# A change to a kernel

A Trainium2 kernel in Tile. Each change is traced through the code before it is run; then its result is given, and at the end why.

## The inputs

From the reference program:

~~~python
D_MODEL = 1024
BATCH = 1
SEQ = 1024
DEPTH = 1
DEC_BATCH = 1
DEC_SEQ = 1024
PAST_LEN = 128
HEAD_DIM = 64
N_HEADS_A = D_MODEL // (2 * HEAD_DIM)
N_HEADS_B = D_MODEL // (2 * HEAD_DIM)
N_KV_B = N_HEADS_B // 4
WIDTH_A = N_HEADS_A * HEAD_DIM
WIDTH_B = N_HEADS_B * HEAD_DIM
MIX_WIDTH = WIDTH_A + WIDTH_B
KV_WIDTH_B = N_KV_B * HEAD_DIM
IN_COLS = 3 * WIDTH_A + WIDTH_B + 2 * KV_WIDTH_B
IN_SPLITS = (WIDTH_A, 2 * WIDTH_A, 3 * WIDTH_A, 3 * WIDTH_A + WIDTH_B, 3 * WIDTH_A + WIDTH_B + KV_WIDTH_B)
DILATED_PATTERNS = ((128, 1), (512, 4), (2048, 16))
N_MEM = 256
N_HEADS_MEM = 4
HEAD_DIM_MEM = D_MODEL // N_HEADS_MEM
D_FF = 2816
CONV_W = 3
GRID_W = 64
ROPE_THETA = 10000.0
Q_BLOCK = 128
LN_EPS = 1e-5
RMS_EPS = 1e-6
kernel_name = 'hybrid_dilated_axial_gqa_encoder'
_first_inputs = setup_inputs
_narrow_inputs = setup_inputs
~~~

The reference program's inputs, by name, type and shape:

~~~text
x_prompt: float32 [1, 1024, 1024]
x_sample: float32 [1, 1024, 1024]
mem_prompt: float32 [1, 256, 1024]
mem_sample: float32 [1, 256, 1024]
w_in: float32 [1, 1024, 2304]
q_norm_g: float32 [1, 64]
k_norm_g: float32 [1, 64]
out_norm_a: float32 [1, 512]
out_norm_b: float32 [1, 512]
w_o: float32 [1, 1024, 1024]
ln1_g: float32 [1, 1024]
ln1_b: float32 [1, 1024]
wc_q: float32 [1, 1024, 1024]
wc_k: float32 [1, 1024, 1024]
wc_v: float32 [1, 1024, 1024]
wc_o: float32 [1, 1024, 1024]
ln2_g: float32 [1, 1024]
ln2_b: float32 [1, 1024]
w_up: float32 [1, 1024, 5632]
conv_w: float32 [1, 3, 2816]
conv_b: float32 [1, 2816]
w_down: float32 [1, 2816, 1024]
ln3_g: float32 [1, 1024]
ln3_b: float32 [1, 1024]
~~~

## The kernel

This version passes the check below. Parts that the changes do not touch are left out, as marked.

~~~python
import itertools
import math
from contextlib import ExitStack
import numpy as np
import concourse.bass as bass
import concourse.tile as tile
from concourse import mybir
F32 = mybir.dt.float32
F32R = mybir.dt.float32r
AF = mybir.ActivationFunctionType
ALU = mybir.AluOpType
X = mybir.AxisListType.X
D = 1024
T = 1024
NT = 8
NMEM = 256
DFF = 2816
NFF = DFF // 128
ALPHA = 2.0 ** 0.25
# ... lines 20 to 26 left out
def shape_constants():
    f = np.float32
    pos = np.arange(T)
# ... lines 30 to 38 left out
    ident = np.eye(128, dtype=f)
# ... lines 40 to 43 left out
    phase = phase.reshape(2, 128, 256).transpose(1, 0, 2)
    band = np.zeros((128, 3, 256), f)
    for j, (i, t0) in enumerate(((0, 0), (1, 64), (7, 768))):
        tq = 128 * i + np.arange(128)[:, None]
        m, rl = np.divmod(np.arange(256)[None, :], 64)
        r, l = np.divmod(rl, 16)
        tk = t0 + 64 * m + 4 * l + r
        band[:, j] = np.where(np.abs(tq - tk) <= 64, f(0), f(BIG))
    return {
        "tabs": np.ascontiguousarray(tabs.reshape(NT, 128, 8, 64).transpose(1, 0, 2, 3)),
        "ident": ident,
        "phase": np.ascontiguousarray(phase),
        "band": np.ascontiguousarray(band),
    }
def bcast_rows(ap, n):
    return bass.AP(tensor=ap.tensor, offset=ap.offset, ap=[[0, 128], [1, n]])
class Trunk:
    def __init__(self, ctx, tc, a, taps=None):
        self.ctx, self.tc, self.nc, self.a = ctx, tc, tc.nc, a
        self.taps = taps or {}
        nc = self.nc
        P = lambda name, bufs=1, **k: ctx.enter_context(tc.tile_pool(name=name, bufs=bufs, **k))
        self.dram = P("dram", 1, space=bass.MemoryType.DRAM)
        self.const = P("const")
        self.resid = P("resid", 2, side="right")
        self.raw = P("raw", 3, side="right")
        self.small = P("small", 4, side="right")
        self.psum = P("psum", 2, space=bass.MemoryType.PSUM)
        self.flip = 0
    def pA(self):
        return self.psum.tile([128, 1024], F32, name="pS")
    def pT(self):
        return self.psum.tile([128, 512], F32, name="pT")
    def pO(self):
        return self.psum.tile([128, 512], F32, name="pO")
    def pB(self):
        self.flip ^= 1
        return self.pT() if self.flip else self.pO()
    def copy(self, out, in_, scale=None):
        if scale is None:
            self.nc.scalar.activation(out, in_, AF.Copy)
        else:
            self.nc.scalar.activation(out, in_, AF.Copy, scale=scale)
    def split(self, hi, lo, src):
        self.copy(hi, src)
        self.dve_mark = self.nc.vector.tensor_sub(lo, src, hi.bitcast(F32))
    def wsplit(self, hi, lo, raw, act=False, dve=False):
        nc = self.nc
        if act:
            self.copy(hi, raw)
        else:
            nc.gpsimd.tensor_scalar(hi, raw, 1.0, 0.0, op0=ALU.mult, op1=ALU.add)
        return (nc.vector if dve else nc.gpsimd).tensor_sub(lo, raw, hi.bitcast(F32))
    def mm3(self, out, sh, sl, mh, ml, start, stop):
        mm = self.nc.tensor.matmul
        mm(out, sh, mh, start=start, stop=False)
        mm(out, sh, ml, start=False, stop=False)
        mm(out, sl, mh, start=False, stop=stop)
    def dma(self, out, in_, more=False):
        with ExitStack() as es:
            for i in ([self.sp_last] if self.sp_last else []) + ([self.hold.pop(0)] if self.hold and not more else []):
                es.enter_context(self.tc.issue_after(i.ins))
            self.sp_last = self.nc.sync.dma_start(out, in_)
    def rpow(self, out, ms, _=None):
        self.nc.gpsimd.tensor_tensor(out, ms, self.neghalf[:, :1].to_broadcast(list(ms.shape)), op=ALU.pow)
    def constants(self):
        nc, a, const = self.nc, self.a, self.const
        self.ident = const.tile([128, 128], F32, name="ident")
        nc.scalar.dma_start(self.ident, a["ident"])
        self.neghalf = const.tile([128, 1], F32, name="neghalf")
        nc.vector.memset(self.neghalf, -0.5)
    def conv_constants(self):
        nc, a, const = self.nc, self.a, self.const
        cw = const.tile([128, 128], F32, name="cw")
        nc.vector.memset(cw, 0.0)
        for j in range(3):
            nc.sync.dma_start(cw[j * NFF:(j + 1) * NFF], a["conv_w"][0, j].rearrange("(f c) -> f c", c=128))
        nc.sync.dma_start(cw[3 * NFF:4 * NFF], a["conv_b"][0].rearrange("(f c) -> f c", c=128))
        p = self.pB()
        nc.tensor.transpose(p[:, :128], cw, self.ident)
        self.cwt = const.tile([128, 4, NFF], F32, name="cwt")
        nc.vector.tensor_copy(self.cwt.rearrange("p j f -> p (j f)"), p[:, :4 * NFF])
    def mem_in(self, xl):
        nc, a = self.nc, self.a
        mm = [self.resid.tile([128, 2, 2, 2, 512], F32R, name="mT", tag="res") for _ in range(2)]
        self.mT = mT = [mm[i // 2][:, i % 2] for i in range(4)]
        for i in range(4):
            m = xl.tile([128, 2, 512], F32, name="xt")
            nc.sync.dma_start(m, a["memT"][:, 2 * i:2 * i + 2])
            self.split(mT[i][:, :, 0], mT[i][:, :, 1], m)
    def cross_prep(self, G, U):
        nc, a, tc = self.nc, self.a, self.tc
        with ExitStack() as es:
            P = lambda name, bufs, side="left": es.enter_context(
                tc.tile_pool(name=name, bufs=bufs, side=side, reuse_waits="tile"))
            ev = P("cev", 8)
            wp = [P(f"cwp{i}", 1) for i in range(4)]
            kp = P("ckt", 6)
# ... lines 142 to 144 left out
            def colblock(w, dt):
                r = self.raw.tile([128, 8, 128], F32, name="raw")
                nc.sync.dma_start(r, a[w][0].rearrange("(k p) c -> p k c", p=128)[:, :, dt * 128:(dt + 1) * 128])
                return r
            def proj(w, dt, scale):
                r = colblock(w, dt)
                t = next(wp).tile([128, 2, 8, 128], F32R, name="wcs")
                self.wsplit(t[:, 0], t[:, 1], r)
                p = self.pB()
                for k in range(8):
                    mk = mT[k // 2]
                    self.mm3(p, t[:, 0, k], t[:, 1, k], mk[:, k % 2, 0], mk[:, k % 2, 1], k == 0, k == 7)
                o = kp.tile([128, 2, 512], F32R, name="kvT")
                self.copy(o[:, 0], p, scale)
                nc.vector.scalar_tensor_tensor(o[:, 1], p, scale, o[:, 0].bitcast(F32),
                                               op0=ALU.mult, op1=ALU.subtract)
                return o
            for h in range(4):
                kt, wq = [], []
                for d in range(2):
                    dt = 2 * h + d
                    kt.append(proj("wc_k", dt, -0.0625))
                    r = self.raw.tile([128, D], F32, name="raw")
                    self.marks.append(nc.sync.dma_start(r, a["wc_qT"][dt * 128:(dt + 1) * 128]))
                    t = next(wp).tile([128, 2, 1024], F32R, name="wcs")
                    self.split(t[:, 0], t[:, 1], r)
                    wq.append(t)
                for k in range(8):
                    p = self.pB()
                    c = slice(k * 128, k * 128 + 128)
                    for d in range(2):
                        self.mm3(p, wq[d][:, 0, c], wq[d][:, 1, c], kt[d][:, 0], kt[d][:, 1], d == 0, d == 1)
                    o = ev.tile([128, 512], F32, name="gev", tag="cev")
                    if k % 2:
                        self.copy(o, p)
                    else:
                        nc.vector.tensor_copy(o, p)
                    cs = slice((h % 2) * 256, (h % 2) * 256 + 256)
                    for g in range(2):
                        nc.sync.dma_start(G[g][h // 2, k, :, cs], o[:, g * 256:(g + 1) * 256])
            for h in range(4):
                vt, wo = [], []
                for d in range(2):
                    dt = 2 * h + d
                    vt.append(proj("wc_v", dt, 1.0))
                    r = self.raw.tile([128, D], F32, name="raw")
                    self.marks.append(nc.sync.dma_start(r, a["wc_o"][0, dt * 128:(dt + 1) * 128]))
                    t = next(wp).tile([128, 2, 1024], F32R, name="wcs")
                    self.wsplit(t[:, 0], t[:, 1], r)
                    wo.append(t)
                for g in range(2):
                    for mt in range(2):
                        c = slice(g * 256 + mt * 128, g * 256 + mt * 128 + 128)
                        for n in range(2):
                            ns = slice(n * 512, n * 512 + 512)
                            p = self.pB()
                            for d in range(2):
                                self.mm3(p, vt[d][:, 0, c], vt[d][:, 1, c],
                                         wo[d][:, 0, ns], wo[d][:, 1, ns], d == 0, d == 1)
                            o = ev.tile([128, 512], F32, name="uev", tag="cev")
                            if n:
                                self.copy(o, p)
                            else:
                                nc.vector.tensor_copy(o, p)
                            self.last_out = nc.sync.dma_start(U[g][n, h * 2 + mt], o)
    def transpose_to(self, t8, k0, src, n):
        nc = self.nc
        p = self.pA()
        for k in range(n):
            nc.tensor.transpose(p[:, k * 128:(k + 1) * 128], src[:, k * 128:(k + 1) * 128], self.ident)
        v = p[:, :n * 128].rearrange("p (k c) -> p k c", k=n)
        self.split(t8[:, 0, k0:k0 + n], t8[:, 1, k0:k0 + n], v)
    def wload(self, src, n=512, fast=0, kps=range(4), after=None, tiles=None):
        out = []
        for kp in kps:
            r = self.raw.tile([128, 2, n], F32, name="raw")
            with self.tc.issue_after(after.ins) if after else ExitStack():
                self.w_dma = self.nc.sync.dma_start(r, src(kp))
            t = tiles[kp] if tiles else self.wts.tile([128, 2, 2, n], F32R, name="wts")
            self.wsplit(t[:, :, 0], t[:, :, 1], r, fast > 0, fast > 1 or (fast == 1 and kp % 2 == 0))
            out.append(t)
        return out
    def gemm(self, out, t8, w, ks=range(8)):
        for k in ks:
            wk = w[k // 2]
            self.mm3(out, t8[:, 0, k], t8[:, 1, k], wk[:, k % 2, 0], wk[:, k % 2, 1], k == 0, k == 7)
    def phase_in(self, g, S, tabd):
# ... lines 232 to 234 left out
        es = ExitStack()
        P = lambda name, bufs=1, side="right": es.enter_context(
            self.tc.tile_pool(name=name, bufs=bufs, side=side, reuse_waits="tile"))
        xl, tabp, wk, vs, t1p = P("xl", 2, "left"), P("tabs"), P("rope", 2), P("vs", 3), P("t1p", 4)
        xT = []
        def x_in(ct):
            xt = xl.tile([128, 8, 128], F32, name="xt")
            t8 = self.t8.tile([128, 2, 8, 128], F32R, name="t8")
            n = 2 if g == 0 and ct == 0 else 1
            for j in range(n):
                k = slice(j * 8 // n, (j + 1) * 8 // n)
                nc.sync.dma_start(xt[:, k], xd[ct, :, k])
                if g == 0 and ct in (1, 3):
                    self.wsplit(t8[:, 0, k], t8[:, 1, k], xt[:, k])
                else:
                    self.split(t8[:, 0, k], t8[:, 1, k], xt[:, k])
            xT.append(t8)
        tabs = tabp.tile([128, NT, 8, 64], F32, name="tabs")
        def load_tabs():
# ... lines 254 to 256 left out
            with self.tc.issue_after(self.w_dma.ins):
                for j in range(0, NT, 2):
                    nc.sync.dma_start(tabs[:, j:j + 2], a["tabs"][:, j:j + 2])
            for q, gn in ((0, "q_norm_g"), (1, "k_norm_g")):
# ... lines 261 to 263 left out
                nc.gpsimd.tensor_mul(c, c, gt[:, None, :].to_broadcast([128, NT, 64]))
                sv = s.rearrange("p t (a b e) -> p t a b e", a=2, b=2)
                gv = gt.rearrange("p (a b e) -> p a b e", a=2, b=2)
                for aa in range(2):
                    for b in range(2):
                        nc.gpsimd.tensor_mul(sv[:, :, aa, b], sv[:, :, aa, b],
                                             gv[:, None, aa, 1 - b].to_broadcast([128, NT, 16]))
            nc.sync.dma_start(tabd, tabs)
        def rope(p, nh, ct, tab, half):
            nb = 64 // (2 * half)
            pv = p.rearrange("p (h b s e) -> p h b s e", h=nh, b=nb, s=2)
            t1 = t1p.tile([128, 512], F32, name="t1")[:, :nh * 64]
            t2 = wk.tile([128, 512], F32, name="t2")[:, :nh * 64]
# ... lines 277 to 279 left out
            tv = t2.rearrange("p (h b s e) -> p h b s e", h=nh, b=nb, s=2)
# ... lines 281 to 287 left out
        def headnorm(p, t1, nh):
            sq = wk.tile([128, 512], F32, name="t2")[:, :nh * 64]
# ... lines 290 to 294 left out
            tv = t1.rearrange("p (h e) -> p h e", h=nh)
            nc.gpsimd.tensor_mul(tv, tv, ss[:, :, None].to_broadcast([128, nh, 64]))
        def va_out(p, ct):
            v = t1p.tile([128, 512], F32, name="t1")
# ... lines 299 to 306 left out
        def qk_out(t1, n, dst, ct, perm):
# ... lines 308 to 312 left out
            if perm:
                p = p.rearrange("p (k l r) -> p k l r", l=16, r=4)
                hi, lo = [v[:, l].rearrange("p k (m r l) -> p (k m) l r", m=2, r=4) for l in range(2)]
            else:
                p = p.rearrange("p (k c) -> p k c", k=n)
                hi, lo = v[:, 0], v[:, 1]
# ... lines 319 to 321 left out
        todo = []
        for ch in range(5):
# ... lines 324 to 329 left out
            first = []
            if ch == 0:
# ... lines 332 to 339 left out
                if g == 0:
                    first = [self.pB() for _ in range(4)]
# ... lines 342 to 345 left out
                w4 = self.resid.tile([128, 4, 2, 2, 256], F32R, name="res")
# ... lines 347 to 349 left out
            for ct in range(NT):
# ... lines 351 to 361 left out
                elif ch == 3:
                    t1 = rope(p, 8, ct, 4, 16)
                    headnorm(p, t1, 8)
                    todo.append((t1, 4, S["qb"], ct, False))
                else:
                    t1 = rope(p[:, :128], 2, ct, 6, 16)
# ... lines 368 to 380 left out
    def attention(self, g, S):
        nc, a = self.nc, self.a
        es = ExitStack()
        P = lambda name, bufs=1: es.enter_context(
            self.tc.tile_pool(name=name, bufs=bufs, reuse_waits="tile"))
# ... lines 386 to 406 left out
        gain = {}
        def gain_loads():
            for nme in ("out_norm_a", "out_norm_b"):
                gain[nme] = gn.tile([128, 512], F32, name=nme)
                self.dma(gain[nme], bcast_rows(a[nme], 512))
        o1s = self.resid.tile([128, 8, 512], F32, name="res")
        o2s = self.resid.tile([128, 8, 512], F32, name="res")
# ... lines 414 to 434 left out
        def a_loads(h):
# ... lines 436 to 444 left out
            hs = slice(h * 64, h * 64 + 128)
# ... lines 446 to 452 left out
        def a_unit(h, kind, u):
            e = {}
            def qk():
# ... lines 456 to 472 left out
                for n in range(4):
                    i = 4 * u + n
                    m = phase[:, i % 2] if kind == 0 else band[:, 0 if i == 0 else (2 if i == 7 else 1)]
                    nc.vector.tensor_tensor_reduce(out=s[:, n], in0=p[:, n * 256:(n + 1) * 256], in1=m,
                                                   scale=1.0, scalar=3.0e38, op0=ALU.add, op1=ALU.min,
# ... lines 478 to 482 left out
            def tp():
                s = e["s"]
                pt = e["pt"] = ptp.tile([128, 4, 2, 128], F32, name="pta", tag="pt")
                for half in range(2):
                    p = self.pT()
                    for c in range(4):
                        nc.tensor.transpose(p[:, c * 128:(c + 1) * 128],
                                            s[:, half * 2 + c // 2, (c % 2) * 128:(c % 2) * 128 + 128], self.ident)
                    o = pt[:, 2 * half:2 * half + 2].rearrange("p a b c -> p (a b c)")
                    if half:
                        nc.vector.tensor_copy(o, p)
                    else:
                        self.copy(o, p)
            def pv1():
                pt = e["pt"]
                po = self.pO()
                hs = slice((h % 2) * 64, (h % 2) * 64 + 64)
                for n in range(4):
                    i = 4 * u + n
                    for j in range(2):
                        if kind == 0:
                            v = hd[h]["v1"][:, 2 * (i // 2) + j, hs]
                        else:
                            v = hd[h]["v2"][:, 7 + j if i == 0 else (9 + j if i == 7 else i - 1 + j), hs]
                        nc.tensor.matmul(po[:, n * 64:(n + 1) * 64], pt[:, n, j], v, start=j == 0, stop=j == 1)
                dst = o1s if kind == 0 else o2s
                nc.vector.tensor_copy(dst[:, 4 * u:4 * u + 4, h * 64:(h + 1) * 64],
                                      po[:, :256].rearrange("p (t e) -> p t e", t=4))
            def pv2():
                pass
            return qk, tp, pv1, pv2
        cmb = {}
        def combine_head():
            o1v = S["o1"].rearrange("(l r) c -> l r c", r=4)
            s1v = S["s1"].rearrange("(l r) c -> l r c", r=4)
# ... lines 518 to 521 left out
            nc.sync.dma_start(st1n.rearrange("p t s h -> p t (s h)"), S["s1"].rearrange("(t p) c -> p t c", p=128))
# ... lines 523 to 534 left out
        def rmsnorm(o, gn):
            self.rmsnorm(o, gn, nm.tile([128, 512], F32, name="rsq"), sm.tile([128, 1], F32, name="rss"))
        def combine(ct):
            o1 = nm.tile([128, 512], F32, name="o1n")
            nc.sync.dma_start(o1, S["o1"][ct * 128:(ct + 1) * 128])
            v1_ = o1.rearrange("p (h e) -> p h e", h=8)
            v2_ = o2s[:, ct].rearrange("p (h e) -> p h e", h=8)
            with self.tc.issue_after(self.pool_mark.ins), self.tc.issue_after(self.dve_mark.ins):
                combine_rows(ct, o1, v1_, v2_)
        def combine_rows(ct, o1, v1_, v2_):
            nc.gpsimd.tensor_mul(v1_, v1_, cmb["w1"][:, ct, :, None].to_broadcast([128, 8, 64]))
            nc.vector.tensor_mul(v2_, v2_, cmb["w2"][:, ct, :, None].to_broadcast([128, 8, 64]))
            nc.gpsimd.tensor_add(o2s[:, ct], o2s[:, ct], o1)
            rmsnorm(o2s[:, ct], gain["out_norm_a"])
        bd = {}
        def b_loads(kv):
            if kv == 0:
                bd["v"] = slot(v2p).tile([128, 8, 2, 128], F32R, name="v2")
                self.dma(bd["v"].bitcast(F32), S["vb"].rearrange("(t p) h u e -> p t h (u e)", p=128))
                bd["ob"] = self.resid.tile([128, 8, 512], F32, name="res")
            bd["ks", kv] = k_load(S["kb"], kv)
        def b_q(h):
            bd["qs", h] = q_load(S["qb"], h)
        def b_unit(cp, h, cc):
            ct = 2 * cp + cc
            key = (cp, h)
            def qk():
# ... lines 562 to 564 left out
                p = self.pA()
                for n in range(2):
                    ns = slice(n * 512, n * 512 + 512)
                    for hl in range(2):
                        nc.tensor.matmul(p[:, ns], q[:, ct * 128:(ct + 1) * 128], ks[:, hl, ns],
# ... lines 570 to 573 left out
                nc.scalar.activation(s, p, AF.Exp, bias=mn, scale=-1.0, accum_out=bd["den", key][:, cc:cc + 1])
            def tp():
                s = bd.pop(("s", ct, h))
                if cc == 0:
                    bd["pt", key] = [ptp.tile([128, 8, 2, 128], F32R, name="ptb", tag="pt") for _ in range(2)]
                hi, lo = bd["pt", key]
                for half in range(2):
                    p = self.pT()
                    for c in range(4):
                        k = half * 4 + c
                        nc.tensor.transpose(p[:, c * 128:(c + 1) * 128], s[:, k * 128:(k + 1) * 128], self.ident)
                    kk = slice(half * 4, half * 4 + 4)
                    psplit(hi[:, kk, cc], lo[:, kk, cc], p, half == 1 and (cp, h) < (3, 5))
            def pv1():
                if cc == 0:
                    return
                hl = bd.pop(("pt", key))
                po = self.pO()
# ... lines 592 to 596 left out
                self.copy(ot[:64, 1], po[64:, :256])
                nc.vector.tensor_add(ot[:64, 0], po[:64, :256], ot[:64, 1])
            def pv2():
                if cc == 0:
                    return
                ot = bd.pop(("ot", key))
                rd = sm.tile([128, 2], F32, name="rd")
                nc.vector.reciprocal(rd, bd.pop(("den", key)))
                po = self.pO()
                for c in range(2):
                    nc.tensor.transpose(po[:, c * 64:(c + 1) * 64], ot[:64, 0, c * 128:(c + 1) * 128], self.ident[:64, :64])
                ob = bd["ob"]
                nc.vector.tensor_mul(ob[:, 2 * cp:2 * cp + 2, h * 64:(h + 1) * 64],
                                     po[:, :128].rearrange("p (t e) -> p t e", t=2),
                                     rd[:, :, None].to_broadcast([128, 2, 64]))
                if h == 7 and cp < 3:
                    for c in range(2):
                        rmsnorm(ob[:, 2 * cp + c], gain["out_norm_b"])
            return qk, tp, pv1, pv2
        units, hooks = [], {}
        def at(i, f, *args):
            hooks.setdefault(i, []).append((f, args))
# ... lines 619 to 628 left out
        for ct in range(NT):
# ... lines 630 to 634 left out
        for i in range(n + 4):
            for f, args in hooks.get(i, []):
                f(*args)
# ... lines 638 to 645 left out
        es.close()
        return o2s, bd["ob"]
    def rmsnorm(self, o, gn, sq, ss):
        nc = self.nc
        nc.scalar.activation(sq, o, AF.Square, accum_out=ss)
        nc.vector.tensor_scalar(ss, ss, 1.0 / 512, RMS_EPS, op0=ALU.mult, op1=ALU.add)
        self.rpow(ss, ss)
        nc.vector.scalar_tensor_tensor(o, o, ss, gn, op0=ALU.mult, op1=ALU.mult)
    def ln_load(self, i):
        nc, a = self.nc, self.a
        g = self.lnp.tile([128, D], F32, name="lng")
        b = self.lnp.tile([128, D], F32, name="lnb")
        nc.sync.dma_start(g, bcast_rows(a[f"ln{i}_g"], D))
        nc.sync.dma_start(b, bcast_rows(a[f"ln{i}_b"], D))
        return g, b
    def layernorm(self, y, gb, cut=0):
        nc = self.nc
        mv = self.small.tile([128, 2], F32, name="bmv")
        rs = self.small.tile([128, 2], F32, name="brs")
        st = self.small.tile([128, 2, 6], F32, name="bst")
        for j in range(2):
            nc.vector.bn_stats(st[:, j], y[:, j * 512:(j + 1) * 512])
        nc.vector.bn_aggr(mv, st)
        nc.vector.tensor_scalar_add(rs[:, 0:1], mv[:, 1:2], LN_EPS)
        self.rpow(rs[:, 0:1], rs[:, 0:1])
        l, r = slice(0, cut), slice(cut, D)
        if cut:
            nc.vector.scalar_tensor_tensor(y[:, l], y[:, l], mv[:, 0:1], gb[0][:, l],
                                           op0=ALU.subtract, op1=ALU.mult)
        nc.vector.tensor_scalar(rs[:, 1:2], mv[:, 0:1], rs[:, 0:1], -1.0, op0=ALU.mult, op1=ALU.mult)
        nc.scalar.activation(y[:, r], y[:, r], AF.Identity, bias=rs[:, 1:2], scale=rs[:, 0:1])
        last = nc.gpsimd.tensor_mul(y[:, r], y[:, r], gb[0][:, r])
        if cut:
            last = nc.gpsimd.tensor_add(y[:, r], y[:, r], gb[1][:, r])
            nc.vector.scalar_tensor_tensor(y[:, l], y[:, l], rs[:, 0:1], gb[1][:, l], op0=ALU.mult, op1=ALU.add)
# ... lines 681 to 692 stand in the diff
        self.dma(gain, bcast_rows(a["out_norm_b"], 512))
        gb = self.ln_load(1)
# ... lines 695 to 701 stand in the diff
            self.transpose_to(t8, 4, ob[:, ct], 4)
            mT.append(t8)
        for ct in range(2):
            m_t(ct)
# ... lines 706 to 717 stand in the diff
                p = self.pB()
                self.gemm(p, mT[ct], w)
                nc.vector.scalar_tensor_tensor(yt(ct)[:, ns], xr, ALPHA, p, op0=ALU.mult, op1=ALU.add)
# ... lines 721 to 743 stand in the diff
                f(*args)
        pT = [[], []]
        for n in range(2):
            w = self.wload(lambda kp: G[g][n, 2 * kp:2 * kp + 2].rearrange("k p c -> p k c"), fast=1)
            for ct in range(NT):
                if ct % 2 == 0:
                    pp = self.t8.tile([128, 2, 2, 4, 128], F32R, name="t8")
                    pT[n] += [pp[:, 0], pp[:, 1]]
                p = self.pB()
# ... lines 753 to 759 stand in the diff
                    nc.scalar.activation(s[:, js], p[:, js], AF.Exp, bias=mn[:, j:j + 1], scale=-1.0,
                                         accum_out=den[:, j:j + 1])
                nc.vector.reciprocal(den, den)
                sv = s.rearrange("p (h k) -> p h k", h=2)
                nc.gpsimd.tensor_mul(sv, sv, den[:, :, None].to_broadcast([128, 2, 256]))
                drain(1)
                todo.append((self.transpose_to, (pT[n][ct], 0, s, 4)))
        for n in range(2):
            ns = slice(n * 512, n * 512 + 512)
            w = self.wload(lambda kp: U[g][n, 2 * kp:2 * kp + 2].rearrange("k p c -> p k c"), fast=1)
            for ct in range(NT):
                p = self.pB()
                for k in range(8):
                    t = pT[k // 4][ct]
                    self.mm3(p, t[:, 0, k % 4], t[:, 1, k % 4], w[k // 2][:, k % 2, 0], w[k // 2][:, k % 2, 1],
                             k == 0, k == 7)
                v = yt(ct)[:, ns]
                nc.vector.scalar_tensor_tensor(v, v, ALPHA, p, op0=ALU.mult, op1=ALU.add)
# ... lines 778 to 872 stand in the diff
        self.constants()
        dt = lambda name, shape: self.dram.tile(shape, F32, name=name)
        G = [dt(f"G{g}", [2, 8, 128, 512]) for g in range(2)]
        U = [dt(f"U{g}", [2, 8, 128, 512]) for g in range(2)]
        tabd = dt("tabd", [128, NT, 8, 64])
        stages = stages or ("in", "prep", "att", "mid", "ffn")
        dumps = {"G0": G[0], "U0": U[0]}
        for g in range(2):
            S = {"qa": dt(f"qa{g}", [128, 2, 4, T]), "ka": dt(f"ka{g}", [128, 2, 4, T]),
                 "va": dt(f"va{g}", [T, 512]), "vc": dt(f"vc{g}", [T, 512]), "vb": dt(f"vb{g}", [T, 2, 2, 64]),
                 "qb": dt(f"qb{g}", [128, 2, 4, T]), "kb": dt(f"kb{g}", [128, 2, 1, T]),
                 "o1": dt(f"o1{g}", [T, 512]), "s1": dt(f"s1{g}", [T, 16])}
            dumps.update({k + str(g): v for k, v in S.items()})
            def gemm_pools(es, n8):
                P = lambda name, bufs, side="left": es.enter_context(
# ... lines 888 to 895 stand in the diff
                    self.phase_in(g, S, tabd)
            if g == 0 and "prep" in stages:
                self.cross_prep(G, U)
            if "att" in stages:
                o2s, ob = self.attention(g, S)
                if "oa" in self.taps:
# ... lines 902 to 912 stand in the diff
            if k in dumps:
                nc.sync.dma_start(v, dumps[k])
def trunk(tc, aps, taps=None, stages=None):
    with ExitStack() as ctx:
        Trunk(ctx, tc, aps, taps).run(stages)
_INS = ["x_prompt", "x_sample", "mem_prompt", "mem_sample", "w_in", "q_norm_g", "k_norm_g", "out_norm_a", "out_norm_b",
        "w_o", "ln1_g", "ln1_b", "wc_q", "wc_k", "wc_v", "wc_o", "ln2_g", "ln2_b", "w_up", "conv_w", "conv_b",
        "w_down", "ln3_g", "ln3_b"]
# ... lines 921 to 927 stand in the diff
        arrays[f"xT{g}"] = np.ascontiguousarray(arrays[n].reshape(NT, 128, 8, 128).transpose(0, 3, 2, 1))
    mem = np.concatenate([arrays["mem_prompt"][0], arrays["mem_sample"][0]], 0)
    arrays["memT"] = np.ascontiguousarray(mem.reshape(512, 8, 128).transpose(2, 1, 0))
    arrays["wc_qT"] = np.ascontiguousarray(arrays["wc_q"][0].T)
    aps = {n: nc.dram_tensor(n, v.shape, mybir.dt.from_np(v.dtype), kind="ExternalInput").ap()
           for n, v in arrays.items()}
    for i in range(2):
        aps[f"out{i}"] = nc.dram_tensor(f"out{i}", (T, D), F32, kind="ExternalOutput").ap()
    with tile.TileContext(nc, schedule_with_timeline_sim=True) as tc:
        trunk(tc, aps)
    r = _run(nc, [arrays], core_ids=[0])
    return tuple(np.asarray(r.results[0][f"out{i}"]).reshape(1, T, D) for i in range(2))
~~~

## The check

Each version is built for the chip and then run in the instruction-level simulator with its race detector on. The run must end, and the outputs must be finite and agree with the reference within bounds. A version can fail by a data race, a semaphore race, a deadlock, NaN or inf, wrong values, a read of memory that it has not written, or a refusal by the build. The simulator fills memory that was never written with NaN and refuses most reads of bytes that still belong to an earlier tile. Tile gives a tile its slot at its first write; tiles of one tag take their slots in the order in which the code first writes them, while other ready work may be reordered; a deadlock over slots is found when the kernel is built.

## Change 1, to the kernel above

~~~diff
--- before.py
+++ after.py
@@ -681,12 +681,13 @@
         else:
             nc.vector.tensor_add(y, y, gb[1])
         return last
-    def phase_mid(self, g, S, o2s, ob, G, U):
+    def phase_mid(self, g, S, o2s, ob, G, U, yD):
         nc, a = self.nc, self.a
         es = ExitStack()
         P = lambda name, bufs=1: es.enter_context(
             self.tc.tile_pool(name=name, bufs=bufs, side="right", reuse_waits="tile"))
-        wk = P("mid", 2)
+        self.lnp = P("lnp")
+        wtile = lambda: self.wk.tile([128, 512], F32, name="wk")
         x = a["x_prompt" if g == 0 else "x_sample"][0]
         w_o = a["w_o"][0].rearrange("(k p) c -> p k c", p=128)
         gain = self.raw.tile([128, 512], F32, name="raw")
@@ -695,7 +696,7 @@
         mT = []
         def m_t(ct):
             if ct >= NT - 2:
-                self.rmsnorm(ob[:, ct], gain, wk.tile([128, 512], F32, name="cs"),
+                self.rmsnorm(ob[:, ct], gain, wtile(),
                              self.small.tile([128, 1], F32, name="rss"))
             t8 = self.t8.tile([128, 2, 8, 128], F32R, name="t8")
             self.transpose_to(t8, 0, o2s[:, ct], 4)
@@ -706,12 +707,12 @@
         y = [self.resid.tile([128, 4, D], F32, name="res") for _ in range(2)]
         yt = lambda ct: y[ct // 4][:, ct % 4]
         x1T = []
-        late = []
+        after = []
         for n in range(2):
             ns = slice(n * 512, n * 512 + 512)
             w = self.wload(lambda kp: w_o[:, 2 * kp:2 * kp + 2, ns], fast=0, after=self.sp_last)
             for ct in range(NT):
-                xr = wk.tile([128, 512], F32, name="xr")
+                xr = wtile()
                 nc.sync.dma_start(xr, x[ct * 128:(ct + 1) * 128, ns])
                 if len(mT) < NT:
                     m_t(len(mT))
@@ -721,23 +722,53 @@
                 if n == 1:
                     self.layernorm(yt(ct), gb)
                     x1T.append(self.t8.tile([128, 2, 8, 128], F32R, name="t8"))
-                    late.append(ct)
-                    if len(late) > 2:
-                        c = late.pop(0)
+                    after.append(ct)
+                    if len(after) > 2:
+                        c = after.pop(0)
                         self.transpose_to(x1T[c], 0, yt(c), 8)
         gb = self.ln_load(2)
-        x2T = []
-        def x2t(x2, ct):
-            c = slice((ct % 4) * 128, (ct % 4) * 128 + 128)
-            for j in range(2):
-                p = self.pB()
-                for k in range(4):
-                    nc.tensor.transpose(p[:, k * 128:(k + 1) * 128],
-                                        yt(ct)[:, (4 * j + k) * 128:(4 * j + k + 1) * 128], self.ident)
-                for i in range(2):
-                    self.split(x2[2 * j + i][:, :, 0, c], x2[2 * j + i][:, :, 1, c],
-                               p[:, i * 256:(i + 1) * 256].rearrange("p (k c) -> p k c", k=2))
-        todo = [(self.transpose_to, (x1T[c], 0, yt(c), 8)) for c in late]
+        bt = {}
+        def btile(i):
+            bt[i] = [self.t8.tile([128, 4, 512], F32R, name="t8") for _ in range(2)]
+        def block(i, j, src):
+            c = slice(j * 128, j * 128 + 128)
+            self.split(bt[i][0][:, :, c], bt[i][1][:, :, c], src.rearrange("p (k t) -> p k t", k=4))
+        quarter = {1: (0, 0), 2: (1, 0), 3: (1, 1)}
+        rawq = lambda r, o, j: yt(2 * j + o)[:, r * 512:(r + 1) * 512]
+        def sums(j):
+            add, sub = [(nc.vector if j == 3 else nc.gpsimd).__getattribute__(o) for o in ("tensor_add", "tensor_sub")]
+            b11, b21, b12, b22 = rawq(0, 0, j), rawq(1, 0, j), rawq(0, 1, j), rawq(1, 1, j)
+            t3, t2, t1, t4 = [wtile() for _ in range(4)]
+            sub(t3, b22, b12)
+            add(t2, t3, b11)
+            sub(t1, b12, b11)
+            sub(t4, b21, t2)
+            for i, t in ((6, t2), (7, t3), (5, t1), (4, t4)):
+                block(i, j, t)
+        def late(j):
+            btile(j)
+            for b in range(j):
+                block(j, b, rawq(*quarter[j], b))
+        def x2t(ct, p=None):
+            p = self.pA() if p is None else p
+            for k in range(8):
+                nc.tensor.transpose(p[:, k * 128:(k + 1) * 128], yt(ct)[:, k * 128:(k + 1) * 128], self.ident)
+            self.copy(yt(ct)[:, :512], p[:, :512])
+            (nc.vector.tensor_copy if ct > 5 else self.copy)(yt(ct)[:, 512:], p[:, 512:])
+            j = ct // 2
+            if ct % 2 == 0:
+                if 0 < j < 3:
+                    late(j)
+                return
+            if j == 0:
+                for i in (6, 7, 5, 4):
+                    btile(i)
+            if j:
+                block(1, j, rawq(0, 0, j))
+            sums(j)
+            for i in range(2, j + 1):
+                block(i, j, rawq(*quarter[i], j))
+        todo = [(self.transpose_to, (x1T[c], 0, yt(c), 8)) for c in after]
         def drain(keep):
             while len(todo) > keep:
                 f, args = todo.pop(0)
@@ -753,7 +784,7 @@
                 self.gemm(p, x1T[ct], w)
                 mn = self.small.tile([128, 2], F32, name="cmn")
                 nc.vector.tensor_reduce(mn, p.rearrange("p (h k) -> p h k", h=2), axis=X, op=ALU.min)
-                s = wk.tile([128, 512], F32, name="cs")
+                s = wtile()
                 den = self.small.tile([128, 2], F32, name="cden")
                 for j in range(2):
                     js = slice(j * 256, j * 256 + 256)
@@ -778,95 +809,192 @@
                 if n == 0:
                     drain(0)
                 else:
-                    if ct % 4 == 0:
-                        x2T.append([self.t8.tile([128, 2, 2, 512], F32R, name="t8") for _ in range(4)])
-                    self.last_ln = self.layernorm(yt(ct), gb, 800 if ct == NT - 1 else 0)
+                    self.layernorm(yt(ct), gb, 800 if ct == NT - 1 else 0)
+                    nc.sync.dma_start(yD[ct], yt(ct))
                     drain(1)
-                    todo.append((x2t, (x2T[-1], ct)))
+                    todo.append((x2t, (ct,)))
+        late(3)
         es.close()
-        return y, x2T, todo
-    def phase_ffn(self, g, y, x2T, todo, out):
+        return bt, todo
+    def ffn_up(self, B, todo, hD):
         nc, a = self.nc, self.a
         es = ExitStack()
         P = lambda name, bufs=1: es.enter_context(
             self.tc.tile_pool(name=name, bufs=bufs, side="right", reuse_waits="tile"))
-        wk = P("ffn", 2)
+        dp = P("ffd", 2)
         w_up = a["w_up"][0].rearrange("(k p) c -> p k c", p=128)
-        w_down = a["w_down"][0]
+        ORDER = (6, 1, 7, 5, 2, 4, 3)
+        spare = []
+        def granule():
+            if not spare:
+                t = self.wts.tile([128, 2, 2, 4, 128], F32R, name="wts")
+                spare.extend([t[:, 0], t[:, 1]])
+            return spare.pop(0)
+        def weights(f):
+            raw = []
+            for col in (f * 128, DFF + f * 128):
+                r = self.raw.tile([128, 8, 128], F32, name="raw")
+                nc.sync.dma_start(r, w_up[:, :, col:col + 128])
+                raw.append(r)
+            a11, a12, a21, a22 = raw[0][:, :4], raw[0][:, 4:], raw[1][:, :4], raw[1][:, 4:]
+            s1, s2, s3, s4 = [self.wk.tile([128, 4, 128], F32, name="wk") for _ in range(4)]
+            nc.gpsimd.tensor_add(s1, a21, a22)
+            nc.gpsimd.tensor_sub(s2, s1, a11)
+            nc.gpsimd.tensor_sub(s3, a11, a21)
+            nc.gpsimd.tensor_sub(s4, a12, s2)
+            w = {}
+            for i, src in zip(ORDER, (s2, a11, s3, s1, a12, a22, s4)):
+                w[i] = granule()
+                self.wsplit(w[i][:, 0], w[i][:, 1], src, True, i in (6, 7, 5, 3))
+            return w
+        class Tile_:
+            pass
+        def begin(f):
+            e = Tile_()
+            e.w = ready.pop(0)
+            u = self.resid.tile([128, 4096], F32, name="res") if f < 2 else sets[f % 2]
+            if f < 2:
+                sets.append(u)
+            e.c, e.v = u[:, :T], u[:, T:2 * T]
+            e.s1, e.u2, e.u3 = [u[:, 2 * T + 512 * i:2 * T + 512 * i + 512] for i in range(3)]
+            if f == 0:
+                pair.extend([self.pA(), self.pA()])
+            p = pair[f] if f < 2 else self.pA()
+            e.bank = {1: p[:, :512], 6: p[:, 512:], 7: self.pT(), 5: self.pO()}
+            for i, j in ((2, 1), (4, 7), (3, 5)):
+                e.bank[i] = e.bank[j]
+            return e
+        sets, pair = [], []
+        def prod(e, i, hf=None):
+            cs = slice(0, 512) if hf is None else slice(256 * hf, 256 * hf + 256)
+            w, b, p = e.w[i], B[i], e.bank[i][:, cs]
+            for k in range(4):
+                for x, l in ((0, 0), (0, 1), (1, 0)):
+                    nc.tensor.matmul(p, w[:, x, k], b[l][:, k, cs], start=i in (1, 6, 7, 5) and k + x + l == 0,
+                                     stop=k == 3 and x == 1, skip_group_check=True)
+            q = lambda t: t[:, cs].rearrange("p (j t) -> p j t", t=128)
+            js = slice(0, 4) if hf is None else slice(2 * hf, 2 * hf + 2)
+            half = lambda t, o: t.rearrange("p (j o t) -> p j o t", j=4, o=2)[:, js, o]
+            add = nc.vector.tensor_add
+            if i == 1:
+                self.copy(e.s1[:, cs], p)
+                add(e.u2[:, cs], e.s1[:, cs], e.bank[6][:, cs])
+            elif i == 7:
+                add(e.u3[:, cs], e.u2[:, cs], p)
+            elif i == 5:
+                add(half(e.v, 1), q(e.u3), q(e.bank[5]))
+            elif i == 2:
+                self.copy(half(e.c, 0), q(e.bank[2]))
+            elif i == 4:
+                add(half(e.v, 0), q(e.u2), q(e.bank[4]))
+            elif i == 3:
+                add(half(e.c, 1), q(e.u2), q(e.bank[3]))
+        def end(e, f):
+            c, v = e.c, e.v
+            d = dp.tile([128, T], F32, name="d")
+            cw = lambda j: self.cwt[:, j, f:f + 1]
+            nc.scalar.activation(d, c, AF.Identity, bias=cw(3), scale=cw(1))
+            nc.vector.scalar_tensor_tensor(d[:, 1:], c[:, :T - 1], cw(0), d[:, 1:], op0=ALU.mult, op1=ALU.add)
+            nc.vector.scalar_tensor_tensor(d[:, :T - 1], c[:, 1:], cw(2), d[:, :T - 1], op0=ALU.mult, op1=ALU.add)
+            nc.scalar.activation(d, d, AF.Gelu)
+            nc.vector.tensor_mul(d, d, v)
+            nc.sync.dma_start(hD[f], d)
+        def x2t():
+            if todo:
+                fn, args = todo.pop(0)
+                fn(*args, pair[1])
+        self.hs, self.wd = [], []
+        last = None
+        ready = [weights(0)]
+        for f in range(NFF):
+            e = begin(f)
+            if f == 0:
+                for i in ORDER:
+                    prod(e, i, 0)
+                    if i in (1, 4):
+                        x2t()
+                ready.append(weights(1))
+                for i in ORDER:
+                    prod(e, i, 1)
+            else:
+                for i in ORDER:
+                    prod(e, i)
+                    if last and i == 7:
+                        end(*last)
+                    if i == 5 and f < NFF - 1:
+                        ready.append(weights(f + 1))
+                    if f == NFF - 1 and i in (7, 5, 2):
+                        self.h_in(hD)
+                        if i != 2:
+                            self.wd_in(0)
+            last = (e, f)
+        end(*last)
+        es.close()
+    def h_in(self, hD):
+        f = len(self.hs)
+        r = self.raw.tile([128, T], F32, name="raw")
+        self.nc.sync.dma_start(r, hD[f])
+        h = self.t8.tile([128, 2, T], F32R, name="t8")
+        self.split(h[:, 0], h[:, 1], r)
+        self.hs.append(h)
+    def wd_in(self, n):
+        f = 2 * len(self.wd)
+        r = self.raw.tile([128, 2, 512], F32, name="raw")
+        self.nc.sync.dma_start(r, self.a["w_down"][0][f * 128:(f + 2) * 128, n * 512:(n + 1) * 512]
+                               .rearrange("(j p) c -> p j c", p=128))
+        t = self.wts.tile([128, 2, 2, 512], F32R, name="wts")
+        self.wsplit(t[:, :, 0], t[:, :, 1], r)
+        self.wd.append(t)
+    def ffn_down(self, B, yD, hD, out):
+        nc, a = self.nc, self.a
+        es = ExitStack()
+        self.lnp = es.enter_context(self.tc.tile_pool(name="lnp", bufs=1, side="right", reuse_waits="tile"))
         gb = self.ln_load(3)
+        y = [self.resid.tile([128, 4, D], F32, name="res") for _ in range(2)]
+        for i in range(2):
+            nc.sync.dma_start(y[i], yD[4 * i:4 * i + 4].rearrange("c p d -> p c d"))
         yt = lambda ct: y[ct // 4][:, ct % 4]
-        def up_w(f, col):
-            r = self.raw.tile([128, 8, 128], F32, name="raw")
-            nc.sync.dma_start(r, w_up[:, :, col:col + 128])
-            t = self.wts.tile([128, 2, 8, 128], F32R, name="wts")
-            if f == 0:
-                self.wsplit(t[:, 0], t[:, 1], r, True, True)
+        K0 = 12
+        hs = self.hs
+        def mm(p, f, ct, w, start, stop):
+            cs = slice(ct * 128, ct * 128 + 128)
+            h, t = hs[f], w[f // 2]
+            self.mm3(p, h[:, 0, cs], h[:, 1, cs], t[:, f % 2, 0], t[:, f % 2, 1], start, stop)
+        def evac(p, ct, n, first):
+            v = yt(ct)[:, n * 512:(n + 1) * 512]
+            if first:
+                nc.vector.scalar_tensor_tensor(v, v, ALPHA, p, op0=ALU.mult, op1=ALU.add)
             else:
-                with self.tc.issue_after(self.last_ln.ins) if f == 1 else ExitStack():
-                    self.wsplit(t[:, 0], t[:, 1], r)
-            return t
-        def up(p, t, hfs):
-            for k in range(8):
-                for w, l in ((0, 0), (0, 1), (1, 0)):
-                    for hf in hfs:
-                        nc.tensor.matmul(p[:, hf * 512:(hf + 1) * 512], t[:, w, k], x2T[hf][k // 2][:, k % 2, l],
-                                         start=k == 0 and w == 0 and l == 0, stop=k == 7 and w == 1)
-        def ff_tile(f):
-            tg, tv = up_w(f, f * 128), up_w(f, DFF + f * 128)
-            pg, pv = self.pA(), self.pA()
-            if f == 0:
-                up(pg, tg, (0,))
-                up(pv, tv, (0,))
-                for fn, args in todo:
-                    fn(*args)
-                up(pg, tg, (1,))
-                up(pv, tv, (1,))
-            else:
-                up(pg, tg, (0, 1))
-            c = wk.tile([128, T], F32, name="c")
-            cw = lambda j: self.cwt[:, j, f:f + 1]
-            nc.scalar.activation(c, pg, AF.Identity, bias=cw(3), scale=cw(1))
-            nc.vector.scalar_tensor_tensor(c[:, 1:], pg[:, :T - 1], cw(0), c[:, 1:], op0=ALU.mult, op1=ALU.add)
-            nc.vector.scalar_tensor_tensor(c[:, :T - 1], pg[:, 1:], cw(2), c[:, :T - 1], op0=ALU.mult, op1=ALU.add)
-            nc.scalar.activation(c, c, AF.Gelu)
-            if f:
-                up(pv, tv, (0, 1))
-            nc.vector.tensor_mul(c, c, pv)
-            h = self.t8.tile([128, 2, T], F32R, name="t8")
-            self.split(h[:, 0], h[:, 1], c)
-            return h
-        def down_w(f):
-            r = self.raw.tile([128, D], F32, name="raw")
-            nc.sync.dma_start(r, w_down[f * 128:(f + 1) * 128])
-            t = self.wts.tile([128, 2, D], F32R, name="wts")
-            self.wsplit(t[:, 0], t[:, 1], r)
-            return t
-        def down(f0, hs):
-            ws = [down_w(f0 + j) for j in range(len(hs))]
-            e = len(hs) - 1
+                nc.vector.tensor_add(v, v, p)
+        for lo, hi, n in ((0, K0, 0), (0, K0, 1), (K0, NFF, 0)):
+            bank = []
+            for _ in range(2):
+                p = self.pA()
+                bank += [p[:, :512], p[:, 512:], self.pT(), self.pO()]
+            if (lo, n) != (0, 0):
+                self.wd = [None] * (lo // 2)
+            for f in range(lo, hi):
+                if f % 2 == 0 and f // 2 >= len(self.wd):
+                    self.wd_in(n)
+                if n == 0:
+                    while len(hs) <= f:
+                        self.h_in(hD)
+                elif len(hs) < NFF:
+                    self.h_in(hD)
+                for ct in range(NT):
+                    mm(bank[ct], f, ct, self.wd, f == lo, f == hi - 1)
             for ct in range(NT):
-                cs = slice(ct * 128, ct * 128 + 128)
-                for n in range(2):
-                    ns = slice(n * 512, n * 512 + 512)
-                    p = self.pB()
-                    for j, h in enumerate(hs):
-                        self.mm3(p, h[:, 0, cs], h[:, 1, cs], ws[j][:, 0, ns], ws[j][:, 1, ns], j == 0, j == e)
-                    v = yt(ct)[:, ns]
-                    if f0 == 0:
-                        nc.vector.scalar_tensor_tensor(v, v, ALPHA, p, op0=ALU.mult, op1=ALU.add)
-                    else:
-                        nc.vector.tensor_add(v, v, p)
-                if f0 + e == NFF - 1:
-                    self.layernorm(yt(ct), gb, 896 if ct >= NT - 2 else 0)
-                    nc.sync.dma_start(out[ct * 128:(ct + 1) * 128], yt(ct))
-        hs = []
-        for f in range(0, NFF, 2):
-            new = [ff_tile(f), ff_tile(f + 1)]
-            if f and f < NFF - 2:
-                down(f - 2, hs)
-                hs = []
-            hs += new
-        down(NFF - 4, hs)
+                evac(bank[ct], ct, n, lo == 0)
+        self.wd = [None] * (K0 // 2)
+        for f in range(K0, NFF, 2):
+            self.wd_in(1)
+        for ct in range(NT):
+            p = self.pB()
+            for f in range(K0, NFF):
+                mm(p, f, ct, self.wd, f == K0, f == NFF - 1)
+            evac(p, ct, 1, False)
+            self.layernorm(yt(ct), gb, 896 if ct >= NT - 2 else 0)
+            nc.sync.dma_start(out[ct * 128:(ct + 1) * 128], yt(ct))
         es.close()
     def run(self, stages=None):
         nc, tc, a = self.nc, self.tc, self.a
@@ -888,8 +1016,8 @@
                     tc.tile_pool(name=name, bufs=bufs, side=side, reuse_waits="tile"))
                 self.wts = P("wts", 6)
                 self.t8 = P("t8", n8)
-                if n8 == 12:
-                    self.lnp = P("lnp", 1, "right")
+                if n8 == 14:
+                    self.wk = P("wk", 4, "right")
             with ExitStack() as es:
                 gemm_pools(es, 8)
                 if "in" in stages:
@@ -902,11 +1030,13 @@
                     nc.sync.dma_start(self.taps["oa"].rearrange("(t p) c -> p t c", p=128), o2s)
                     nc.sync.dma_start(self.taps["ob"].rearrange("(t p) c -> p t c", p=128), ob)
             with ExitStack() as es:
-                gemm_pools(es, 12)
+                gemm_pools(es, 14)
                 if "mid" in stages:
-                    y, x2T, todo = self.phase_mid(g, S, o2s, ob, G, U)
+                    yD, hD = dt(f"yD{g}", [NT, 128, D]), dt(f"hD{g}", [NFF, 128, T])
+                    B, todo = self.phase_mid(g, S, o2s, ob, G, U, yD)
                 if "ffn" in stages:
-                    self.phase_ffn(g, y, x2T, todo, a["out0" if g == 0 else "out1"])
+                    self.ffn_up(B, todo, hD)
+                    self.ffn_down(B, yD, hD, a["out0" if g == 0 else "out1"])
             if stages[-1] != "ffn":
                 break
         for k, v in self.taps.items():
@@ -921,7 +1051,7 @@
 def kernel(**inputs):
     import concourse.bacc as _bacc
     from concourse.bass_utils import run_bass_kernel_spmd as _run
-    nc = _bacc.Bacc("TRN2", target_bir_lowering=False, num_devices=1)
+    nc = _bacc.Bacc("TRN2", target_bir_lowering=False, num_devices=1, dynamic_dma_scratch_size=1024)
     arrays = {n: np.ascontiguousarray(inputs[n]) for n in _INS}
     arrays.update(shape_constants())
     for g, n in enumerate(("x_prompt", "x_sample")):
~~~

### Trace

1. The hunks, in order.
- `phase_mid` head: pool `mid` goes, `lnp` becomes local, scratch comes from `self.wk` (tag `wk`).
- `late` is renamed `after`.
- New `btile`, `block`, `sums`, `late`, `x2t`: seven B operands of two `t8` tiles each; `yt(ct)` is overwritten by its transpose.
- The LN2 result goes to `yD`; `late(3)` closes the phase.
- `ffn_up`: a seven-product Strassen-Winograd scheme; banks `pS`, `pT`, `pO`; `res` sets; `wts` granules; output to `hD`.
- `h_in`, `wd_in`, `ffn_down`: eight banks open, `hs` in `t8`.
- `run`: `t8` 12 to 14 slots, `wk` 4 slots, DRAM tiles `yD`, `hD`.
- `dynamic_dma_scratch_size=1024`.

2. Order of `x2t`. In the n == 1 loop `drain(1)` precedes the append. After ct=0 todo is [0]; after ct=1 it is [0,1]; at ct=2 `x2t(0)` runs; at ct=7 `x2t(5)` runs, leaving [6,7]. So 0 to 5 run in `phase_mid`, then `late(3)`, then 6 and 7 in `ffn_up`.

3. Who writes each block?
- `x2t(1)`: `btile` 6,7,5,4; `sums(0)`.
- `x2t(2)`: `late(1)`, block (1,0).
- `x2t(3)`: (1,1), `sums(1)`.
- `x2t(4)`: `late(2)`, blocks (2,0),(2,1).
- `x2t(5)`: (1,2), `sums(2)`, (2,2).
- `late(3)`: (3,0..2), from `yt(1)`, `yt(3)`, `yt(5)`, all transposed by then.
- `x2t(7)`: (1,3), `sums(3)`, (2,3), (3,3).

All 28 blocks are written. For f=0, hf=0 reads `b[l][:, k, 0:256]`, blocks 0 and 1, which are ready. hf=1 is traced after `x2t(7)`, called at `i == 4`. The `yD[ct]` store is traced before the overwrite of `yt(ct)`, and Tile orders that pair.

4. Is the algebra right? `rawq(r,o,j)` is k-half r of token tile 2j+o: b11=(0,0), b21=(1,0), b12=(0,1), b22=(1,1). t1=b12−b11, t3=b22−b12, t2=b22−b12+b11, t4=b21−t2. The zip gives w6=s2, w1=a11, w7=s3, w5=s1, w2=a12, w4=a22, w3=s4. Products: P1=a11·b11, P2=a12·b21, P3=s4·b22, P4'=a22·t4, P5=s1·t1, P6=s2·t2, P7=s3·t3.
- c even = bank 1 after `prod(2)` = a11b11+a12b21, gate on even tiles.
- `u2` = P1+P6, `u3` = u2+P7.
- v odd = u3+P5. v even = u2+(P7+P4'). c odd = u2+(P5+P3).

Scalar test: a11=1, a12=2, a21=3, a22=5, b11=1, b12=2, b21=3, b22=7. s=(8,7,−2,−5), t=(1,6,5,−3). P1=1, P6=42, P7=−10, P5=8, P4'=−15, P3=−35. u2=43, u3=33. v odd 41 = 3·2+5·7. v even 18 = 3+15. c odd 16 = 2+14. All match. `half` places (j,o) at token (2j+o)·128, natural order for the convolution.

5. Written-bits. Products 2, 4, 3 carry no `start` and add onto 1, 7, 5. The Trainium skill, "PSUM — Partial Sum Buffer", says a first matmul clears the bits of the whole bank but not the data, and a synchronised mid-group read is allowed. For f=0, hf=0 finishes all seven products before hf=1's `start` clears the bank; hf=1's columns 256:512 are set again by its own writes before 2, 4, 3 add. Banks 1 and 6 are separate 2 KiB halves of `pS`. Each `add` has one PSUM input: `e.s1` is the SBUF copy. The sums hold.

6. `pair[1]` reuse. `pS` has 2 slots, `pair[0]` and `pair[1]`. `x2t(6)`, `x2t(7)` transpose into `pair[1]` and copy out; f=1 starts 6 and 1 there with `start`. f=2's `pA()` waits for `pair[0]`, whose readers lie in f=0. No cycle arises.

7. `res` slots, 2 of them. `y[0]` is last read in `late(3)` and `x2t(5)`; the f=0 set takes its slot, and those readers need no `res` slot. `y[1]` is last read in `x2t(7)`, so the f=1 set follows it. `u[:, 2T+512·2 : +512]` ends at 3584 of 4096. For set reuse, f=2 writes `s1`, `u2`, `u3` first, `end(0)` was traced in f=1, and `end(f−1)` at `i == 7` reads the other set. `ffn_down`'s `y` loads wait for `end(20)` and `end(21)`, which need no `y`.

8. `t8` slots, 14. During the U loop 8 `pp` tiles are live, each released after its two token tiles' n == 1 matmuls: `pT[0][ct]` and `pT[1][ct]` free two tiles per odd ct. At ct=3, `x2t(1)` needs 8 tiles; matmuls through ct=3 have released 4 `pp`, so 4+8=12. At ct=4, 4+10=14. After ct=5, 2+10; at ct=6, `late(2)` makes 2+12=14. `late(3)` follows ct=7's matmuls: 14. The peak equals the pool, and the releasing matmuls precede in program order.

9. `h_in` at f=21, after i=7, 5, 2. All 14 slots are B tiles. B6, B1 and B7 have finished their last use, so 6 slots are free for 3 tiles. `hD[0..2]` were stored long before. In `ffn_down` pass (0,12,0) holds hs 0..11, 12 tiles. Pass (0,12,1) calls `h_in` while `len(hs) < 22`, once per f: at f=0 hs12 (13 live), f=1 hs13, with hs0 released by f=0's matmuls. The count stays at or below 14, and f=9 brings hs21. The last two passes read hs12..21.

10. `wts` slots, 6 tiles of 2 granules. Seven granules per f, released in `ORDER`. `weights(1)` after hf=0 of f=0: f=0 holds tiles 0..3, f=1 needs the spare half plus tiles 4, 5, 6. Tile 6 waits for tile 0, released by hf=1's products 6 and 1. Does the blocked split stall them? Tile 6's first write is the ScalarE copy for w4 of f=1. `prod(1)`'s matmuls need B1 block 3 from `x2t(7)`, traced earlier, and no later ScalarE work, so tile 0 releases. Later trips load at `i == 5`, with w6, w1, w7, w5 done: at most 2 old tiles, or 3 with the shared one, and at most 4 new; matmuls for 2, 4 free the excess, but they wait on the ScalarE copy `e.s1` and vector adds traced earlier only. Odd f=1: tiles 3..6, after i=5 tiles 5 (w5,w2)... granules 7..13 leave w2,w4,w3 = 11,12,13 in tiles 5, 6; f=2 takes 7..10: 6 live. 154 granules leave no spare. At f=21, 2 old tiles plus 2 `wd` fit; the final loop holds 5.

11. `wk`, 4 slots. `sums` and `weights` each need exactly 4, released by splits that need `t8` or `wts` slots cleared in steps 8 and 10. In the G loop two pending `s` tiles plus the new one make 3.

12. `ffn_down` banks: 2×`pS`, 2×`pT`, 2×`pO`, eight banks, evacuated before the next pass. `evac` applies ALPHA once per n. `self.wd` indexing: `[None]*6` puts f=12 at index 6. f 0..21 is covered for both n.

13. Space per partition. `wts` 48 KiB, `t8` 14×8=112, `res` 32, `raw` 12, `wk` 8, `lnp` or `ffd` 8: 220 KiB = 225280 B. `const`: 512+32+512+352=1408. `small`: 6 tags×4×32, plus `bst` 4×64, near 1024. Total about 227700. The Trainium skill, "SBUF — State Buffer", gives 224 KiB active less the scratch: 229376−1024=228352. About 650 B remain; other `small` tags lie in lines left out. The printed DMAs use the sync and scalar queues, not the scratch ring.

14. Weighing. No fault follows from the printed lines. The thin points are the space margin, then the exact `t8` peak, then rounding in the Strassen sums, carried in hi/lo fp32 form. The riskiest access is the add onto an already read bank, closed by `start=i in (1, 6, 7, 5) and k + x + l == 0`. The forecast is a pass.

Verdict before the run: it passes the check (chance of passing: 66 in 100).

### Result

The version deadlocked.

~~~text
DeadlockException: Deadlock detected!
Tile wk_7712 (needed by I-7713, InstDMACopy from kernel.py::716) is waiting for a slot of tag 'wk' (without tag= or offset=, a tile's tag is its name) of pool 'wk' (bufs=4); all of that tag's slots are held by wk_7540, wk_7583, wk_7626, wk_7669.
Tile lng_8280 (needed by I-8282, InstDMACopy from kernel.py::658) is waiting for a slot of tag 'lng' (without tag= or offset=, a tile's tag is its name) of pool 'lnp' (bufs=1); all of that tag's slots are held by lng_7484.
Tile lnb_8281 (needed by I-8283, InstDMACopy from kernel.py::659) is waiting for a slot of tag 'lnb' (without tag= or offset=, a tile's tag is its name) of pool 'lnp' (bufs=1); all of that tag's slots are held by lnb_7485.
Tile res_7518 (needed by I-7582, InstTensorScalarPtr from kernel.py::721) is waiting for a slot of tag 'res' (without tag= or offset=, a tile's tag is its name) of pool 'resid' (bufs=2); all of that tag's slots are held by res_3356, res_4449.
Tile wts_7878 (needed by I-7879, InstTensorScalarPtr from kernel.py::95) is waiting for a slot of tag 'wts' (without tag= or offset=, a tile's tag is its name) of pool 'wts' (bufs=6); all of that tag's slots are held by wts_7522, wts_7527, wts_7532, wts_7537, wts_7868, wts_7873.
Tile raw_8284 (needed by I-8285, InstDMACopy from kernel.py::222) is waiting for a slot of tag 'raw' (without tag= or offset=, a tile's tag is its name) of pool 'raw' (bufs=3); all of that tag's slots are held by raw_7482, raw_7876, raw_7881.
Tile pO_7735 (needed by I-7736, InstMatmult from kernel.py::99) is waiting for a slot of tag 'pO' (without tag= or offset=, a tile's tag is its name) of pool 'psum' (bufs=2); all of that tag's slots are held by pO_7557, pO_7643.
Tile pT_7784 (needed by I-7785, InstMatmult from kernel.py::99) is waiting for a slot of tag 'pT' (without tag= or offset=, a tile's tag is its name) of pool 'psum' (bufs=2); all of that tag's slots are held by pT_7600, pT_7686.
[cut]
~~~

## Trying a fix

`wk_7712` is the fifth `xr` load (`kernel.py::716`); the four holders are the `xr` tiles of ct 0 to 3. Each is freed by the ALPHA operation at line 721, the first of which, `I-7582`, waits for `res_7518`, which is `y[0]`. Its two slots are held by `o2s` and `ob`, whose last readers are in `m_t(7)`. Two `m_t` calls precede the loop and one follows each `xr`, so `m_t(6)` and `m_t(7)` come at ct=4 and ct=5. Their `rmsnorm` scratch is now `wtile()`, queued behind the fifth `xr`: a cycle. Previously `cs` had its own tag. The other printed waits follow; the message is cut. A repair must place both scratch tiles ahead of the `xr` tiles. Tracing all `m_t` calls first does so without space; `sums`, `weights` and the G loop show no such cycle.

~~~diff
--- before.py
+++ after.py
@@ -703,5 +703,5 @@
             self.transpose_to(t8, 4, ob[:, ct], 4)
             mT.append(t8)
-        for ct in range(2):
+        for ct in range(NT):
             m_t(ct)
         y = [self.resid.tile([128, 4, D], F32, name="res") for _ in range(2)]
~~~

Both scratch tiles now come before any `xr`, so `m_t(7)` depends on no `y` write; `o2s` and `ob` are released, `y[0]` gets its slot and the `xr` tiles drain. Eight `mT` tiles fit in 14 `t8` slots, and no bytes are added. The later condition on `len(mT)` becomes false. What remains is a fault hidden behind the first: the exact `t8` peak of 14, the `wts` turnover at f=0 or the accumulation onto banks already read. The recounts hold, so a pass is likelier. Chance of passing: 72 in 100.

The patched version passed the check.

The run confirms the cure: the build ends its ordering and the check passes, though the patched version was not run on a chip. It gives up the traced interleaving of `m_t(2)` to `m_t(7)` with the `xr` loads and products. "A repair must place both scratch tiles ahead of the `xr` tiles" is too strong: a separate tag for the `rmsnorm` scratch, as `cs` was, would also break the cycle, though with `wk` kept at four slots its 2048 bytes a slot exceed the margin counted in step 13. Both scratch tiles placed behind no more than two `xr` tiles would also find free slots among the four.

## Why change 1 failed

The deciding rule is Tile's, printed with the check: tiles of one tag are first written in code order, while other ready work may be reordered. The passing kernel has the same dependence on the `res` slots. There the scratch tag `cs` could run ahead of stalled `xr` loads, so `m_t(7)` could finish and free `o2s` and `ob`. The build yields no kernel.

On a chip. The build stops while the instructions are being ordered, so no program exists and nothing reaches a chip.

The trace in hindsight. No step visited the `w_o` loop. Step 1 noted "scratch comes from `self.wk` (tag `wk`)" but not that two tags, `cs` and `xr`, became one. Step 11 counted only `sums`, `weights` and the G loop, and never asked whether four shared slots serve wherever two plus two did. Step 7 began with `y` already holding the `res` slots and never asked how `y[0]` gets one.

The printed code shows the fault: `return o2s, bd["ob"]` leaves both slots of `P("resid", 2, side="right")` taken when the loop starts.

Step 14's "No fault follows from the printed lines" is therefore false. Step 13's "6 tags" is five printed tags besides `bst`, so 896 bytes. Step 7 also names `x2t(5)` as a last reader of `y[0]`, but that call reads only `yt(4)` and `yt(5)`, which lie in `y[1]`, so `late(3)` alone is the last reader. Step 10's "or 3 with the shared one" is too many, since the shared tile is one of the two old ones. None of these three slips bears on the fault. The trace named no second fault. Of its thin points, the space margin and the `t8` peak of 14 stand unchanged in the patched version, which passed the check.

To carry over. When a change merges two tile tags into one, list every allocation of the merged tag in code order. Check whether the tiles that fill its slots wait, through data or through the slot of any other tag, on a later tile of the same tag.
